# A change to a kernel

A Trainium2 kernel in raw Bass. Each change is traced through the code before it is run; then its result is given, and at the end why.

## The inputs

From the reference program:

~~~python
D_MODEL = 1024
BATCH = 1
SEQ = 256
DEPTH = 1
GRID_W = 64
CTX_LEN = 256
EPS = 1e-6
N_MOD = 6
D_HY = 512
HY_ORDER = 2
HY_BANDS = 16
HY_EMB = 1 + 2 * HY_BANDS
HY_FFN = 64
HY_DECAY_TARGET = 1e-2
HY_FAST_PCT = 0.3
HY_SLOW_PCT = 1.5
NA_HEADS = 8
HEAD_DIM = 64
D_NA = NA_HEADS * HEAD_DIM
WIN_ROWS = 8
WIN_COLS = 16
ROPE_THETA = 10000.0
NEG_INF = -1e30
PEER_HEADS = 8
PEER_N_KEYS = 128
PEER_N_EXPERTS = PEER_N_KEYS * PEER_N_KEYS
PEER_TOPK = 16
PEER_D_KEY = 256
PEER_D_HALF = PEER_D_KEY // 2
PEER_BLOCK = 128
COL_HY = 0
COL_Q = COL_HY + 3 * D_HY
COL_K = COL_Q + D_NA
COL_V = COL_K + D_NA
COL_G_HY = COL_V + D_NA
COL_G_NA = COL_G_HY + D_MODEL
N_PROJ = COL_G_NA + D_MODEL
DEPTH_2 = 2
N_HEADS = 8
HEAD_DIM_2 = 128
N_KV_HEADS = 2
Q_PER_KV = N_HEADS // N_KV_HEADS
ATTN_WIDTH = N_HEADS * HEAD_DIM_2
KV_WIDTH = N_KV_HEADS * HEAD_DIM_2
IDX_HEADS = 8
IDX_DIM = 64
TOPK_MAX = 256
Q_BLOCK = 128
ROPE_THETA_2 = 500000.0
ROPE_FRACTION = 4
SSD_EXPAND = 2
SSD_HEAD_DIM = 64
def setup_inputs(seed=0):
    out = dict(first_inputs(seed))
    for name, value in second_inputs(seed + 1).items():
        if name != "x":
            out[name + "_2"] = value
    return out
def setup_inputs(seed=0):
    import zlib
    import numpy as np
    out = dict(_drawn_inputs(seed))
    spreads = {}
    factors = {'q_norm_g': 5.428,
     'k_norm_g': 4.98,
     'na_rpb': 13.408,
     'ssd_conv_b_2': 4.934,
     'ssd_norm_w_2': 3.517,
     'ffn_conv_b_2': 5.364,
     'norm_final_w_2': 8.05,
     'hy_sin_freq': 3.373,
     'norm_ffn_w_2': 4.513}
    for name, (base, spread) in spreads.items():
        noise = np.random.default_rng([zlib.crc32(name.encode()), seed]).standard_normal(out[name].shape)
        drawn = base * np.exp(spread * noise) if base else spread * noise
        out[name] = jnp.asarray(drawn.astype(out[name].dtype))
    for name, factor in factors.items():
        out[name] = (out[name] * factor).astype(out[name].dtype)
    return out
~~~

## The kernel

This version passes the check below. Parts that the changes do not touch are left out, as marked.

~~~python
import math
from contextlib import ExitStack
import numpy as np
import concourse.bass as bass
from concourse import mybir
from concourse.alu_op_type import AluOpType as ALU
ACT = mybir.ActivationFunctionType
F32 = mybir.dt.float32
F32R = mybir.dt.float32r
I32 = mybir.dt.int32
U32 = mybir.dt.uint32
AX = mybir.AxisListType.X
P = 128
SEQ, D = 256, 1024
TT = SEQ // P
KD = D // P
# ... lines 17 to 19 left out
D_HY, NA_HEADS, HD = 512, 8, 64
# ... lines 21 to 30 left out
FT = FFN // P
# ... lines 32 to 40 left out
def chunked(w, nk, nn):
    K, N = w.shape
# ... lines 43 to 74 left out
def hyena_constants():
# ... lines 76 to 94 left out
    not0 = np.ones((P, 1))
    not0[0] = 0
    c["not_first"] = not0
    tt = np.linspace(0.0, 1.0, L, dtype=np.float32)[:, None]
    wv = (2.0 * math.pi / L) * np.arange(L, dtype=np.float32)[:, None]
    b = np.linspace(1e-4, BANDS - 1.0, BANDS, dtype=np.float32)[None, :]
# ... lines 101 to 107 stand in the diff
def pack(parts):
    at, where = 0, {}
    for n, v in parts.items():
        where[n] = (at, v.shape[1])
        at += v.shape[1]
    return np.ascontiguousarray(np.concatenate(list(parts.values()), 1), dtype=np.float32), where
def lay_out(i):
# ... lines 115 to 118 left out
    o["consts"], w_c = pack(shape_constants())
    o["hyc"], w_h = pack(hyena_constants())
    w_in, b_in = i["w_in"][0], i["b_in"][0]
    cols = {
        "c": np.stack([columns(i["c"][0]), columns(i["c_ctx"])], 2).reshape(P, -1),
        "g1n": columns(i["norm1_g"][0]), "g2n": columns(i["norm2_g"][0]),
        "b_ada": columns(i["b_ada"][0]), "b_hy": columns(b_in[: 3 * D_HY]),
        "cw": np.concatenate([columns(i["hy_conv_w"][0][j]) for j in range(3)], 1),
        "cb": columns(i["hy_conv_b"][0]),
# ... lines 128 to 156 left out
    bias = i["na_rpb"][0][:, dr[:, None, :, None], dc[None, :, None, :]].reshape(NA_HEADS, TT, P, SEQ)
# ... lines 158 to 187 left out
    o["w2_dn"] = np.stack([chunked(dn[l], 1, D) for l in range(LAYERS)])
    return {k: np.ascontiguousarray(v) for k, v in o.items()}, {"consts": w_c, "hyc": w_h, "cols": w_v, "hyw": w_w}
def psum_banks(order):
    bank, before, held, r = {}, {}, [0] * BANKS, 0
# ... lines 192 to 198 left out
        bank[(name, i)], before[(name, i)] = b, held[b]
        held[b] += 1
    return bank, before
def psum_order():
    g = []
    add = lambda name, n=1, first=0: g.extend((name, first + i) for i in range(n))
    def ada(ch):
        g.append(("ada", ch))
        if ch >= 1:
# ... lines 208 to 216 stand in the diff
        g.extend([("spec", 4 * o + i) for i in range(4)] + [("zqkv", 2 + 4 * o + i) for i in range(4)])
        g.extend([("conv", 4 * o + i) for i in range(4)])
        if o == 0:
            add("yrow", 2)
    add("naT", 8), add("nacT", 4)
    for h in range(NA_HEADS + 1):
        if h < NA_HEADS:
            g.extend([("nas", 2 * h), ("nas", 2 * h + 1)])
        if h >= 1:
            if h % 2 == 0:
                g.extend([("gate", h - 2), ("gate", h - 1)])
            g.extend([("nap", 2 * h - 2), ("nap", 2 * h - 1), ("nao", h - 1)])
    add("mix", 8), add("mT", 4), add("gb", 2), add("mT", 4, 4), add("wout", 4)
    add("hfT", KD)
    for q in range(4):
        for i in range(4):
            g.append(("pq", 4 * q + i))
            if 4 * q + i == 0:
                add("hfrow", 4)
        g.append(("ps", q))
# ... lines 237 to 239 left out
    for l in range(LAYERS):
# ... lines 241 to 247 left out
        add(L + "X", 8), add(L + "Brow", 1), add(L + "cb", 2)
        add(L + "st", 4)
        for i in range(0, SSD_G * TT, 2):
            if i:
                g.extend([(L + "y", i - 1), (L + "yo", i - 1)])
            g.extend([(L + "gate", i), (L + "gate", i + 1), (L + "y", i)])
        i = SSD_G * TT
        g.extend([(L + "y", i - 1), (L + "yo", i - 1)])
        add(L + "pa", 4), add(L + "yT", 16), add(L + "ps", 2), add(L + "mT", 4), add(L + "ps", 2, 2)
        add(L + "mT", 4, 4), add(L + "wo", 4)
        add(L + "fT", KD), add(L + "up", 2 * FT)
# ... lines 259 to 264 stand in the diff
def weight_order(turn):
    w = []
    def rows(name, out, n, groups, k_parts=4, l=None, first=0, split=True, width=CHUNK):
        for j in range(n):
            a, b = groups(j)
            for k in range(k_parts):
                ends = k == k_parts - 1
                w.append((name, l, first + j * k_parts + k, width, turn[(out, b)] + 1 if ends else turn[(out, a)],
                          ends, split))
    def features(name, out, n, l=None):
        w.extend((name, l, j, CHUNK, turn[(out, j)] + 1, True, True) for j in range(n))
    two = lambda j: (2 * j, 2 * j + 1)
    rows("w_ada", "ada", ADA_FIRST, lambda j: (j, j), split=False)
    features("w_in_hy", "zhy", 12)
    rows("w_in", "zqkv", 3, lambda j: ((0, 1), (2, 5), (6, 9))[j])
    for h in range(1, NA_HEADS + 1):
        for k in range(2):
            kp, c = 2 * ((h - 1) % 2) + k, (h - 1) // 2
            done = turn[("nap", 2 * h - 2)] if kp < 2 else turn[("gate", 2 * c)] if kp == 2 else turn[("gate", 2 * c + 1)] + 1
            w.append(("w_in", None, 12 + 4 * c + kp, CHUNK, done, kp == 3, True))
        w.extend(("w_adaT", None, DOTS_PER_HEAD * (h - 1) + i, CHUNK, turn[("nao", h - 1)] + 1, True, False)
# ... lines 286 to 316 left out
    def done(self, ins):
        self.n += 1
        ins.then_inc(self.steps, 1)
        self.last = (self.steps, self.n)
    def reaches(self, ins, sem, value):
        ins.then_inc(sem, 1)
        self.last = (sem, value)
    def settle(self):
        self.eng.wait_ge(*self.last)
def build(nc, d, where, out):
    ctx = ExitStack()
    sb = lambda n, cols, rows=P, dt=F32: ctx.enter_context(nc.sbuf_tensor(n, [rows, cols], dt))
# ... lines 329 to 342 left out
    w_lo = ctx.enter_context(nc.sbuf_tensor("w_lo", [P, SPLIT_RING, CHUNK], F32R))
# ... lines 344 to 348 left out
    consts, cols = sb("consts", n_c), sb("cols", n_v)
    dve_junk = sb("dve_junk", D)
    small = sb("small_values", 1024)
    ARENA = 24520
    arena = sb("arena", ARENA)
# ... lines 354 to 357 left out
    def V(name, j=0, n=1):
        a, _ = where["cols"][name]
        return cols[:, a + j:a + j + n]
    def area(at, *shape):
        n = int(np.prod(shape))
        assert at + n <= ARENA, (at, n)
        ap = arena[:, at:at + n]
        if len(shape) == 2:
            ap = ap.rearrange("p (a b) -> p a b", b=shape[1])
        if len(shape) == 3:
            ap = ap.rearrange("p (a b c) -> p a b c", b=shape[1], c=shape[2])
        return ap
    def sm(at, n):
        return small[:, at:at + n]
    ident, upto, ones, zeros = K("ident"), K("upto"), K("ones"), K("causal")[:, 0:P]
    ss, std, rinv = sm(0, 4), sm(4, 4), sm(8, 4)
    cT = sm(12, 16).rearrange("p (k v) -> p k v", v=2)
    adaT = sm(28, 32).rearrange("p (k v) -> p k v", v=2)
    mod_a = sm(92, 24).rearrange("p (s k) -> p s k", k=8)
    one_row = sm(116, 128)
    nsum, nstd, ninv = sm(244, 48), sm(292, 48), sm(340, 48)
    amax, asum, ainv = sm(388, 16), sm(404, 16), sm(420, 16)
    dt_s = sm(436, 64)
    adt = sm(500, 64)
    acs_s, last_s = sm(564, 64), sm(628, 32)
    eacs, dstate = sm(724, 64), sm(788, 32)
    negA = sm(820, 32)
    lnw = sm(852, 4)
    gsum, gstd, ginv = sm(856, 8), sm(864, 8), sm(872, 8)
# ... lines 387 to 392 stand in the diff
    def S(name):
        if name not in sems:
            sems[name] = ctx.enter_context(nc.semaphore(name))
        return sems[name]
# ... lines 397 to 434 left out
    def bank(name, i):
        return psum[:, bank_of[(name, i)], :]
    def wait_filled(eng, name, i):
        due(eng, name, i)
        eng.wait_ge(psum_filled, turn[(name, i)] + 1)
    def read_value(name, i):
        return bank_read[bank_of[(name, i)]], before_of[(name, i)] + 1
    def wait_read(eng, name, i):
        due(eng, name, i)
        eng.wait_ge(*read_value(name, i))
    hyc_n = sum(n for _, n in where["hyc"].values())
    hyw_n = sum(n for _, n in where["hyw"].values())
    A_K = hyc_n
    A_G = A_K + 5120
    A_R = A_G + 2048
    hyc = arena[:, 0:hyc_n]
    def HC(name):
        a, n = where["hyc"][name]
        return hyc[:, a:a + n]
    def HC3(name, n):
        return HC(name).rearrange("p (k n) -> p k n", n=n)
    def HW(name):
        a, n = where["hyw"][name]
        return arena[:, A_R + a:A_R + a + n]
    Kr = area(A_K, 2, 2, 512)
    Ki = area(A_K + 2048, 2, 2, 512)
    Kr0 = area(A_K + 4096, 2, 512)
    G = area(A_G, 2, D)
    A_F = A_R + hyw_n
    filt = area(A_F, 2, 4, 512)
    A_FT = A_F + 4096
    mlp_h = area(A_FT, SEQ)
# ... lines 467 to 473 stand in the diff
    modT = [area(A_F, KD, SEQ), area(A_F + 2048, KD, SEQ), area(6144, KD, SEQ)]
    ada_row = area(A_CTX + 2048, 2, 512)[0:2]
    zcT = area(A_R, 12, SEQ)
    qkv = area(A_R + 3072, TT, 1536)
# ... lines 478 to 484 stand in the diff
    tmp_a = dve_junk[:, 0:512]
    y1T = zcT[:, HY_T:2 * HY_T, :]
    HY_AT, NA_AT = KD, KD + HY_T
    qk_g = area(A_G, 2 * HD)
    rope_gc = area(A_G + 128, TT, 2, HD)
    rope_gs = area(A_G + 384, TT, 2, HD)
    na_sq = area(A_G + 640, TT, 512)
    naqT = area(5120, 8, SEQ)
    nakcT = area(7168, 4, SEQ)
    assert 8192 <= A_G
    nabias = area(A_M, 2, TT * SEQ)
    namask = area(A_M + 1024, TT * SEQ)
    nap = [area(A_M + 1536, 2, 512), area(0, 2, 512)]
    napT = area(A_M + 2560, 4, SEQ)
    bias_gate = [qkv[:, 1, 0:D], area(A_R + 8192, D)]
    def sig(n):
        return area(A_R + 512 * n, 512) if n < 6 else qkv[:, 0, 512 * (n - 6):512 * (n - 5)]
    merged = area(6144, TT, D)
    assert 6144 + 2048 <= A_G
# ... lines 504 to 565 left out
    cb = area(11008, 8, P)
# ... lines 567 to 579 left out
    final_w = area(12032, D)
    amax2, asum2, ainv2 = sm(12, 8), sm(20, 8), sm(28, 8)
    x64, u64, v64 = sm(40, 64), sm(104, 64), sm(168, 64)
    dtb, alog, dskip = sm(244, 64), sm(308, 64), sm(372, 64)
# ... lines 584 to 592 left out
    def row_b(name, a, n):
        return d[name][0:1, a:a + n].to_broadcast([P, n])
    block = ctx.enter_context(nc.Block())
    def finish(sp):
        for t in range(TT):
            sp.wait_ge(S("out_ready"), t + 1)
            sp.dma_start(out[:, t, :], x[:, t, :]).then_inc(S("out_stored"), 16)
# ... lines 600 to 608 stand in the diff
            if c >= RING:
                if c - RING in split_turn:
                    sp.wait_ge(*low_done(split_turn[c - RING]))
                else:
                    sp.wait_ge(*used(c - RING))
            src = d[name][i] if l is None else d[name][l, i]
            sp.dma_start(wring[:, c % RING, 0:n], src).then_inc(weights_in[c % RING], 16)
        finish(sp)
    @block.tensor
    def _(pe):
        state = {"turn": 0, "chunk": 0}
        def open_(name, i, early=False):
            if not early:
                assert turn[(name, i)] == state["turn"], (name, i, order[state["turn"]])
                state["turn"] += 1
            if before_of[(name, i)]:
                pe.wait_ge(bank_read[bank_of[(name, i)]], before_of[(name, i)])
            return bank(name, i)
        def close(ins):
            ins.then_inc(psum_filled, 1)
# ... lines 629 to 643 left out
        mm = lambda o, a, b, start, stop: nc.tensor.matmul(o, a, b, start=start, stop=stop, skip_group_check=True)
# ... lines 645 to 656 left out
        def rows_mm(o, a0, nk, t, w, n, start=True, stop=True, at=0):
            W = w[0].shape[-1] // nk
            part = lambda wt, k: w[wt is w_lo][:, k * W + at:k * W + at + n]
# ... lines 660 to 678 left out
        def feature_mm(name, l, out_, i, ready=None):
            w = take(name, l)
            o = open_(out_, i)
            part = lambda wt, k: w[wt is w_lo][:, k * P:(k + 1) * P]
            close(product(o[:, 0:SEQ], part, lambda at_, k: at_[:, k, :], 0, KD, False, True, True,
                          ready))
        def transposes(name, i, srcs):
            o = open_(name, i)
            for j, s in enumerate(srcs):
                n = s.shape[0]
                m = nc.tensor.transpose(o[0:s.shape[-1], j * n:(j + 1) * n], s, ident[0:n, 0:n])
            close(m)
        tile = lambda t: slice(t * P, (t + 1) * P)
        def ada_columns(ci):
            wait_read(pe, "ada", ci)
            o = open_("adaT", ci)
# ... lines 695 to 697 left out
            close(m)
        def ada(ch):
            o = open_("ada", ch)
            for kk in range(KD):
                if kk % 2 == 0:
                    w = take("w_ada")
                wk = w[:, kk % 2 * 512:kk % 2 * 512 + 512]
                m = mm(o[0:2, :], cT[:, kk, :], wk, kk == 0, kk == KD - 1)
                if kk % 2 and kk < KD - 1:
                    chunk_used(m)
# ... lines 708 to 719 stand in the diff
                pe.wait_ge(S("mlp_h"), i)
            rhs = HC("feats")[0:64, :] if i == 0 else mlp_h[0:64, :]
# ... lines 722 to 739 stand in the diff
                o = open_("dftf", 4 * o_ + i)
                f, kind = i % 2, i // 2
                for t in range(TT):
                    m = mm(o, HC3("dft_s" if kind else "dft_c", SEQ)[:, t, tile(f)],
                           filt[:, t, 2 * o_ + kind, :], t == 0, t == TT - 1)
                close(m)
            o = open_("nyq", o_)
# ... lines 747 to 762 stand in the diff
            for t in range(TT):
                wait_read(pe, "vrow" if o_ == 0 else "yrow", t)
            for i in range(4):
                f, kind = i // 2, i % 2
                o = open_("spec", 4 * o_ + i)
                for t in range(TT):
                    m = mm(o, HC3("dft_i" if kind else "dft_c", SEQ)[:, t, tile(f)], vrow[:, t, :],
                           t == 0, t == TT - 1)
                close(m)
            columns_of_rows("w_in", None, [("zqkv", 2 + 4 * o_ + n) for n in range(4)], [0, 0, KD, KD])
            pe.wait_ge(S("product_ready"), 2 * o_ + 2)
            for m_ in range(HY_T):
                o = open_("conv", 4 * o_ + m_)
                for f in range(2):
                    mm(o[:, 0:SEQ], prod_r[:, f, tile(m_)], HC3("idft_r", SEQ)[:, f, :], f == 0, False)
                    m = mm(o[:, 0:SEQ], prod_i[:, f, tile(m_)], HC3("idft_i", SEQ)[:, f, :], False, f == 1)
                close(m)
# ... lines 780 to 814 left out
        def half_gates(h):
            c, part = (h - 1) // 2, (h - 1) % 2
# ... lines 817 to 834 left out
        def gate_rows(name, first, part):
            pe.wait_ge(S("ada_cols"), part)
# ... lines 837 to 894 left out
        for l in range(LAYERS):
# ... lines 896 to 1014 left out
            for c in range(FT // 2 + 1):
# ... lines 1016 to 1019 left out
                if c == FT // 2:
                    pe.wait_ge(S("glu_ready"), FT * l + FT)
                    last_two = [take("w2_dn", l), take("w2_dn", l)]
                    for n in DOWN_ORDER:
# ... lines 1024 to 1028 left out
                        close(m)
# ... lines 1030 to 1035 left out
                                    at=512 * (n // 2))
                    chunk_used(m)
            state["turn"] += 4
    @block.scalar
    def _(act):
# ... lines 1041 to 1048 stand in the diff
                act.wait_ge(*used(split_chunks[n - SPLIT_RING]))
            if second_block <= c < second_block + SPLIT_RING:
                act.wait_ge(S("pair_used"), split_freed(n % SPLIT_RING * CHUNK))
            width = wplan[c][3]
# ... lines 1053 to 1057 left out
        def read_out(name, i, out_, in_, func=ACT.Copy, **kw):
            wait_filled(act, name, i)
            a.reaches(A(out_, in_, func, **kw), *read_value(name, i))
        def norm_std(n, srcs):
            for s_, v in enumerate(srcs):
                a.done(A(xs[:, s_ % TT, :], v, ACT.Square, accum_out=ss[:, s_:s_ + 1]))
                a.settle()
            a.reaches(A(std[:, 0:len(srcs)], ss[:, 0:len(srcs)], ACT.Sqrt, scale=1.0 / D, bias=K("epscol")),
                     S("std_ready"), n + 1)
        def norm_tiles(n, halves, ready):
            a.done(A(lnw[:, 0:1], K("epscol"), ACT.Sqrt))
            summed = []
            for i in halves:
# ... lines 1071 to 1074 left out
                part = ss[:, 2 + t:3 + t] if second else ss[:, t:t + 1]
                a.done(A(xs[:, t, half], x[:, t, half], ACT.Square, accum_out=part))
                a.settle()
                if second:
                    a.reaches(A(std[:, t:t + 1], part, ACT.Sqrt, scale=1.0 / D, bias=mean_half[:, t:t + 1]),
                             S("tile_std"), 2 * n + t + 1)
                else:
                    a.done(A(mean_half[:, t:t + 1], part, ACT.Identity, scale=1.0 / D, bias=K("epscol")))
                    summed.append(t)
        def queries_high():
            act.wait_ge(S("ada_cols"), 1)
            for k in range(KD):
                wait_filled(act, "hfT", k)
                a.reaches(A(a_hi[:, k, :], bank("hfT", k)[:, 0:SEQ], ACT.Identity, scale=mod_a[:, 2, k:k + 1],
                            bias=ada_col[:, 8 + k:9 + k]), S("modulated_hi"), 2 * KD + k + 1)
        def modulated_high(n):
            for k in range(KD):
                wait_read(act, ("hT0", "hcT")[n], k)
# ... lines 1093 to 1095 left out
        a.reaches(A(cT, V("c", 0, 16).rearrange("p (k v) -> p k v", v=2), ACT.Silu), S("c_ready"), 1)
        def ada_row_out(ch):
            if ch >= 2:
                wait_filled(act, "adaT", ch - 2)
# ... lines 1100 to 1121 stand in the diff
                wait_filled(act, "dftf", 4 * o_ + i)
                b_ = bank("dftf", 4 * o_ + i)
                if kind == 0 and f == 0:
                    a.done(A(Kr0[:, o_, :], b_, ACT.Copy))
                    a.settle()
                read_out("dftf", 4 * o_ + i, (Ki if kind else Kr)[:, o_, f, :], b_)
            read_out("nyq", o_, Kr0[0:1, o_, :], bank("nyq", o_)[0:1, :])
# ... lines 1129 to 1137 stand in the diff
            for t in range(TT):
                wait_read(act, "zqkv", 2 * part + t)
                a.reaches(A(na_sq[:, t, :], qkv[:, t, 512 * part:512 * part + 512], ACT.Square), S("na_squares"),
                          2 * part + t + 1)
        def norm_roots(part, at, n):
            act.wait_ge(S("na_sumsq"), part + 1)
            a.reaches(A(nstd[:, at:at + n], nsum[:, at:at + n], ACT.Sqrt, scale=1.0 / HD, bias=K("epscol")),
                      S("na_std"), part + 1)
# ... lines 1146 to 1148 left out
        for t in range(TT):
            read_out("yrow", t, vrow[:, t, :], bank("yrow", t))
# ... lines 1151 to 1155 left out
        for g in range(8):
            read_out("naT", g, naqT[:, g, :], bank("naT", g)[:, 0:SEQ])
# ... lines 1158 to 1167 left out
        for h in range(NA_HEADS + 1):
            if h < NA_HEADS:
                for t in range(TT):
# ... lines 1171 to 1174 left out
                    read_out("nas", 2 * h + t, nap[h % 2][:, t, :], bank("nas", 2 * h + t), ACT.Exp,
                             bias=amax[:, 2 * h + t:2 * h + t + 1],
# ... lines 1177 to 1232 left out
        for l in range(LAYERS):
# ... lines 1234 to 1350 left out
            for c in range(FT // 2):
                for m_ in range(4):
# ... lines 1353 to 1356 left out
                    a.reaches(A(conv_o[:, c % 2 * 4 + m_, :], bank(L + "up", n)[:, 0:SEQ], ACT.Identity,
                                bias=V(f"fcb{l}", col), scale=V(f"fcw{l}", 2 * 2 * FT + col)),
# ... lines 1359 to 1369 left out
    def _(dve):
        v = Progress(dve, S("vector_steps"))
        T = nc.vector
# ... lines 1373 to 1380 left out
        def readv(name, i, ins):
            v.reaches(ins, *read_value(name, i))
# ... lines 1383 to 1413 left out
        def queries_in():
# ... lines 1415 to 1419 left out
            for k in range(KD):
# ... lines 1421 to 1423 left out
                made.append(v.last)
# ... lines 1425 to 1427 left out
        def read_low(name, i, hi, lo, in_, scale=None):
            wait_filled(dve, name, i)
            dve.wait_ge(S("read_high"), hi_turn[(name, i)] + 1)
            if scale is None:
                ins = T.tensor_tensor(lo, in_, hi.bitcast(F32), ALU.subtract)
            else:
                ins = T.scalar_tensor_tensor(out=lo, in0=in_, scalar=scale, in1=hi.bitcast(F32), op0=ALU.mult,
                                             op1=ALU.subtract)
            readv(name, i, ins)
        def tt(o, a_, b_, op):
            v.done(T.tensor_tensor(o, a_, b_, op))
        def ts(o, a_, s1, s2, op0, op1=None):
            v.done(T.tensor_scalar(o, a_, s1, s2, op0, op1) if op1 is not None else
                   T.tensor_scalar(o, a_, s1, None, op0))
        def stt(o, a_, s_, b_, op0, op1):
# ... lines 1443 to 1448 stand in the diff
                adaT[:, 4 * ci:4 * ci + 4, :], bank("adaT", ci)[:, 0:8].rearrange("p (j v) -> p j v", v=2),
                V("b_ada", 4 * ci, 4).unsqueeze(2).to_broadcast([P, 4, 2]), ALU.add))
        for i in range(3):
            if i:
                ada_out(i - 1)
            wait_filled(dve, "mlp", i)
            readv("mlp", i, T.tensor_scalar(u, bank("mlp", i)[0:64, 0:SEQ], V(f"f{i + 1}b")[0:64, :],
                                            V("freq")[0:64, :], ALU.add, ALU.mult))
            v.settle()
            ts(kk, u, 1.0 / (2 * math.pi), MAGIC, ALU.mult, ALU.add)
            v.settle()
            ts(kk, kk, -MAGIC, None, ALU.add)
            for cc in (C1, C2_, C3):
                v.settle()
                stt(u, kk, -cc, u, ALU.mult, ALU.add)
            v.settle()
            v.reaches(T.tensor_scalar(u, u, 3.1415925, -3.1415925, ALU.min, ALU.max), S("mlp_arg"), i + 1)
        ada_out(2)
        dve.wait_ge(S("qk_g_in"), 16)
        ts(qk_g[:, 0:HD], qk_g[:, 0:HD], HD ** -0.5, None, ALU.mult)
        v.settle()
        for t in range(TT):
            for part in range(2):
                g_ = qk_g[:, HD * part:HD * part + HD]
                tt(rope_gc[:, t, part, :], K("rope_c")[:, HD * t:HD * t + HD], g_, ALU.mult)
                halves = lambda ap: ap.rearrange("p (f b e) -> p f b e", b=2, e=16)
                for ab in range(2):
# ... lines 1476 to 1524 stand in the diff
            wait_filled(dve, "zqkv", n)
            o = qkv[:, t, j * 512:(j + 1) * 512] if src == 0 else kvc[:, t, (j - 1) * 512:j * 512]
            readv("zqkv", n, T.tensor_tensor(o, bank("zqkv", n), bias_qkv[:, j * 512:(j + 1) * 512], ALU.add))
        for n in range(2):
            projected(n)
        def gated_parts(at_, value, gate, sem, n):
# ... lines 1531 to 1533 left out
            v.reaches(T.tensor_tensor(a_lo[:, at_, :], value, a_hi[:, at_, :].bitcast(F32), ALU.subtract), sem, n)
        heads = lambda ap: ap.rearrange("p (h e) -> p h e", e=HD)
        quarters = lambda ap: ap.rearrange("p (h f b e) -> p h f b e", f=2, b=2, e=16)
        def roped_rows(part):
            for t in range(TT):
                row, t2 = qkv[:, t, 512 * part:512 * part + 512], dve_junk[:, 0:512]
                tt(heads(na_sq[:, t, :]), heads(row), rope_gc[:, t, part:part + 1, :].to_broadcast([P, 8, HD]), ALU.mult)
                for ab in range(2):
                    gs = rope_gs[:, t, part, :].rearrange("p (f b e) -> p f b e", b=2, e=16)[:, :, ab, :]
                    tt(quarters(t2)[:, :, :, ab, :], quarters(row)[:, :, :, 1 - ab, :],
                       gs.unsqueeze(1).to_broadcast([P, 8, 2, 16]), ALU.mult)
# ... lines 1545 to 1587 left out
        for o_ in range(2):
# ... lines 1589 to 1678 left out
        v.reaches(T.scalar_tensor_tensor(out=mod_a[:, 2, :], in0=ada_col[:, 16:24], scalar=1.0, in1=V("g2n", 0, 8),
                                        op0=ALU.add, op1=ALU.mult), S("ada_cols"), 1)
        dve.wait_ge(S("sig_ready"), 8)
        for n in range(8):
# ... lines 1683 to 1688 left out
            else:
                readv("mix", n, T.tensor_tensor(sg, bank("mix", n), sg, ALU.mult))
                v.settle()
                ins = T.tensor_tensor(mg, mg, sg, ALU.add)
# ... lines 1693 to 1701 left out
        for n in range(4):
# ... lines 1703 to 1705 left out
            tmp = dve_junk[:, 512 * (n % 2):512 * (n % 2) + 512]
# ... lines 1707 to 1709 left out
            ins = T.tensor_tensor(xv, xv, tmp, ALU.add)
# ... lines 1711 to 1847 left out
        def conv_in(name, i, o, wcol, bcol, taps, stride, col):
# ... lines 1849 to 1851 left out
            for j in range(1, taps):
                v.settle()
                ins = T.scalar_tensor_tensor(out=o[:, j:SEQ], in0=ps[:, 0:SEQ - j],
# ... lines 1855 to 1860 left out
        for l in range(LAYERS):
# ... lines 1862 to 1892 left out
            def index_scores(t):
# ... lines 1894 to 1896 left out
                for h in range(IDX_HEADS):
# ... lines 1898 to 1901 left out
                    ins = T.scalar_tensor_tensor(out=sc, in0=bank(L + "is", b_)[:, at * n_keys:(at + 1) * n_keys],
# ... lines 1903 to 2004 left out
            for c in range(TT):
                wait_filled(dve, L + "cb", c)
                readv(L + "cb", c, T.tensor_tensor(cb[:, 4 * c:4 * c + 4, :],
                                                   bank(L + "cb", c).rearrange("p (g q) -> p g q", q=P),
                                                   bc(upto, 1, [P, 4, P]), ALU.mult))
            v.settle()
            def ssd_y(i):
# ... lines 2012 to 2015 left out
                if c:
                    wait_filled(dve, L + "yo", i)
                    tmp = yo_part
# ... lines 2019 to 2039 left out
            for t in range(TT):
                ins = T.tensor_tensor(X[:, t, :], X[:, t, :], zs[:, t, :], ALU.mult)
# ... lines 2042 to 2048 left out
            for t in range(TT):
                xg = X[:, t, :].rearrange("p (g e) -> p g e", e=512)
                ins = T.tensor_tensor(xg, xg, bc(ginv[:, 4 * t:4 * t + 4], 2, [P, 4, 512]), ALU.mult)
# ... lines 2052 to 2057 left out
            for n in range(8):
# ... lines 2059 to 2067 left out
                else:
                    readv(L + name, m_, T.tensor_tensor(sg, bank(L + name, m_), sg, ALU.mult))
                    v.settle()
                    ins = T.tensor_tensor(mg, mg, sg, ALU.add)
# ... lines 2072 to 2093 left out
            for c in range(FT // 2):
                for m_ in range(4):
# ... lines 2096 to 2099 left out
                    for j in (1, 2):
                        ins = T.scalar_tensor_tensor(out=o[:, j:SEQ], in0=ps[:, 0:SEQ - j],
# ... lines 2102 to 2123 left out
        for t in range(TT):
            dve.wait_ge(S("tile_std"), 4 * LAYERS + t + 1)
            v.done(T.reciprocal(rinv[:, t:t + 1], std[:, t:t + 1]))
            v.settle()
            v.reaches(T.scalar_tensor_tensor(out=x[:, t, :], in0=x[:, t, :], scalar=rinv[:, t:t + 1], in1=final_w,
# ... lines 2129 to 2134 stand in the diff
            if low_turn[n][0] != "pool":
                return
            pool.wait_ge(hi_ready, n + 1)
            width, r = wplan[c][3], n % SPLIT_RING
# ... lines 2139 to 2142 left out
            nc.gpsimd.tensor_tensor(w_lo[:, r, 0:half], wring[:, c % RING, 0:half],
                                    w_hi[:, r, 0:half].bitcast(F32), ALU.subtract)
            nc.gpsimd.tensor_tensor(w_lo[:, r, half:width], wring[:, c % RING, half:width],
                                    w_hi[:, r, half:width].bitcast(F32), ALU.subtract).then_inc(lo_ready, 1)
# ... lines 2147 to 2152 left out
        for h in range(NA_HEADS):
            if h == 1:
                wait_filled(pool, "naT", 7)
                pool.dma_start(dve_junk[:], row_b("c_row", 0, D)).then_inc(S("c_row_in"), 16)
# ... lines 2157 to 2190 left out
        pool.dma_start(final_w, row_b("final_w", 0, D)).then_inc(S("final_w_in"), 16)
        due(pool, f"L{LAYERS - 1}.dn", 3)
    ctx.close()
def kernel(**inputs):
    import concourse.bacc as bacc
    from concourse.bass_utils import run_bass_kernel_spmd
    arrays, where = lay_out(inputs)
# ... lines 2198 to 2204 left out
~~~

## The check

Each version is built for the chip and then run in the instruction-level simulator with its race detector on. The run must end, and the outputs must be finite and agree with the reference within bounds. A version can fail by a data race, a semaphore race, a deadlock, NaN or inf, wrong values, a read of memory that it has not written, or a refusal by the build. The simulator fills memory that was never written with NaN and refuses most reads of bytes that still belong to an earlier tile.

## Change 1, to the kernel above

~~~diff
--- before.py
+++ after.py
@@ -101,7 +101,7 @@
     feats = np.concatenate([tt, np.cos(b * wv), -np.sin(b * wv)], -1)
     ft = np.zeros((P, L))
     ft[: feats.shape[1]] = feats.T
-    c["feats"] = ft
+    c = {"feats": ft, **c}
     dl = np.abs(np.linspace(math.log(1e-2) / 1.5, math.log(1e-2) / 0.3, D_HY, dtype=np.float32))
     c["decay"] = tiles(np.exp(-tt.astype(np.float32) * dl))
     return {n: np.ascontiguousarray(v.reshape(P, -1), dtype=np.float32) for n, v in c.items()}
@@ -208,9 +208,10 @@
             g.append(("adaT", ch - 1))
     for i in range(3):
         ada(i), g.append(("mlp", i))
-    ada(3), add("filter", 8), g.append(("adaT", 3)), add("absum", 2)
+    ada(3), g.extend(("filter", i) for i in FILTER_ORDER), g.append(("adaT", 3))
     for o in range(2):
         g.extend([("dftf", 4 * o + i) for i in range(4)] + [("nyq", o)])
+    add("absum", 2)
     add("hT0", KD), add("hcT", KD)
     add("zhy", 12), add("zqkv", 2), add("vrow", 2)
     for o in range(2):
@@ -259,6 +260,7 @@
         g.extend((L + "dn", i) for i in DOWN_ORDER)
     return g
 DOWN_ORDER = (0, 2, 1, 3)
+FILTER_ORDER = [4 * t + 2 * o + j for o in range(2) for t in range(TT) for j in range(2)]
 ADA_FIRST, ADA_DOTS, DOTS_PER_HEAD, LATE_DOTS = 4, 32, 3, 8
 LATE_AFTER = [("mix", 1), ("mix", 3), ("mix", 5), ("mix", 7)] + [("mT", KD - 1)] * 4
 LATE_AT = [2, 4, 6, 8, 9, 10, 11, 12]
@@ -387,6 +389,7 @@
     wi_s = sm(880, 16)
     best8 = sm(896, 8)
     mean_half = sm(904, 2)
+    hy_bias, hy_first, hy_last = sm(908, 12), sm(920, 12), sm(932, 12)
     ada_sum = sm(968, ADA_DOTS)
     ada_col = sm(28, 64)[:, 32:64]
     sems = {}
@@ -467,7 +470,9 @@
     mlp_k = area(A_FT + 256, SEQ)
     mlp_u = area(A_FT + 512, SEQ)
     rnorm = area(A_FT + 1024, 2, 512)
-    fabs = area(A_FT + 2048, 2, 2, 512)
+    fabs = [[area(A_FT + 2048 + 1024 * t, 2 * 512) for t in range(TT)],
+            [area(A_G + 640, 2 * 512), area(A_FT + 6144, 2 * 512)]]
+    xs0 = area(A_R, TT, D)
     xs = area(A_FT + 2048, TT, D)
     A_CTX = A_FT + 4096
     xc = area(A_CTX, TT, D)
@@ -478,7 +483,6 @@
     kvc = area(A_R + 6144, TT, D)
     bias_qkv = area(A_R + 8192, 1536)
     A_M = A_R + 9728
-    zpre = area(A_M, 4, SEQ)
     vrow = area(A_M + 1024, TT, 512)
     prod_r = area(A_M, 2, 512)
     prod_i = area(A_M + 2048, 2, 512)
@@ -600,9 +604,11 @@
         sp.wait_ge(S("out_stored"), 16 * TT)
     @block.sync
     def _(sp):
-        sp.dma_start(consts[:], d["consts"]).then_inc(S("consts_in"), 16)
-        sp.dma_start(x[:], d["x"].rearrange("p (a b) -> p a b", b=D)).then_inc(S("x_in"), 16)
         for c, (name, l, i, n, *_) in enumerate(wplan):
+            if c == 4:
+                sp.dma_start(consts[:], d["consts"]).then_inc(S("consts_in"), 16)
+            if c == 4 * ADA_FIRST:
+                sp.dma_start(x[:], d["x"].rearrange("p (a b) -> p a b", b=D)).then_inc(S("x_in"), 16)
             if second_block <= c < second_block + RING:
                 sp.wait_ge(S("pair_used"), wring_freed(c % RING))
                 sp.wait_ge(S("pair_dot"), PICKS - 1)
@@ -708,12 +714,13 @@
             close(m)
             if ch >= 1:
                 ada_columns(ch - 1)
-        pe.wait_ge(S("consts_in"), 16)
         pe.wait_ge(S("c_ready"), 1)
         for i in range(3):
+            if i == 1:
+                pe.wait_ge(S("consts_in"), 16)
             ada(i)
             if i == 0:
-                pe.wait_ge(S("hyc_in"), 16)
+                pe.wait_ge(S("feats_in"), 16)
                 pe.wait_ge(S("hyw_in"), 16)
             o = open_("mlp", i)
             if i:
@@ -722,18 +729,13 @@
             close(mm(o[0:64, 0:SEQ], HW(f"f{i + 1}")[0:64, :], rhs, True, True))
         ada(3)
         pe.wait_ge(S("mlp_h"), 3)
-        for t in range(TT):
-            for j in range(4):
-                o = open_("filter", 4 * t + j)
-                close(mm(o, mlp_h[0:64, tile(t)], HW("f4")[0:64, j * 512:(j + 1) * 512], True, True))
+        pe.wait_ge(S("f4_in"), 16)
+        for i in FILTER_ORDER:
+            o = open_("filter", i)
+            t, j = i // 4, i % 4
+            close(mm(o, mlp_h[0:64, tile(t)], HW("f4")[0:64, j * 512:(j + 1) * 512], True, True))
         ada_columns(3)
-        for o_ in range(2):
-            o = open_("absum", o_)
-            pe.wait_ge(S("fabs_ready"), 2 * o_ + 2)
-            for t in range(TT):
-                for j in range(2):
-                    m = mm(o, ones, fabs[:, t, j, :], t + j == 0, t + j == 2)
-            close(m)
+        pe.wait_ge(S("hyc_in"), 16)
         for o_ in range(2):
             pe.wait_ge(S("filters_ready"), o_ + 1)
             for i in range(4):
@@ -747,16 +749,20 @@
             for t in range(TT):
                 m = mm(o[0:1, :], HC("alt")[:, t:t + 1], filt[:, t, 2 * o_, :], t == 0, t == TT - 1)
             close(m)
+        for o_ in range(2):
+            o = open_("absum", o_)
+            pe.wait_ge(S("abs_added"), o_ + 1)
+            close(mm(o, ones, rnorm[:, o_, :], True, True))
         pe.wait_ge(S("scaled"), 1)
         for k in range(KD):
-            transposes("hT0", k, [xs[:, t, tile(k)] for t in range(TT)])
+            transposes("hT0", k, [xs0[:, t, tile(k)] for t in range(TT)])
         for k in range(KD):
             transposes("hcT", k, [xc[:, t, tile(k)] for t in range(TT)])
         for m_ in range(12):
             feature_mm("w_in_hy", None, "zhy", m_, None if m_ else lambda k: pe.wait_ge(S("modulated_lo"), k + 1))
         columns_of_rows("w_in", None, [("zqkv", 0), ("zqkv", 1)], [0, 0])
         pe.wait_ge(S("modulated_lo"), 2 * KD)
-        pe.wait_ge(S("conv_done"), 4)
+        pe.wait_ge(S("conv_done"), 1)
         for t in range(TT):
             transposes("vrow", t, [zcT[:, m_, tile(t)] for m_ in range(HY_T)])
         for o_ in range(2):
@@ -1041,8 +1047,9 @@
         a = Progress(act, S("scalar_steps"))
         A = nc.scalar.activation
         act.dma_start(cols[:], d["cols"]).then_inc(S("cols_in"), 16)
-        act.dma_start(arena[:, A_R:A_R + hyw_n], d["hyw"]).then_inc(S("hyw_in"), 16)
-        act.dma_start(hyc, d["hyc"]).then_inc(S("hyc_in"), 16)
+        f4_at, feats_n = where["hyw"]["f4"][0], where["hyc"]["feats"][1]
+        act.dma_start(arena[:, A_R:A_R + f4_at], d["hyw"][:, 0:f4_at]).then_inc(S("hyw_in"), 16)
+        act.dma_start(hyc[:, 0:feats_n], d["hyc"][:, 0:feats_n]).then_inc(S("feats_in"), 16)
         def weights_high(n, c):
             act.wait_ge(weights_in[c % RING], 16 * (c // RING + 1))
             if n >= SPLIT_RING:
@@ -1100,22 +1107,22 @@
             read_out("ada", ch, ada_row[0:2, ch % 2, :], bank("ada", ch)[0:2, :])
         for i in range(3):
             ada_row_out(i)
+            if i == 0:
+                act.dma_start(arena[:, A_R + f4_at:A_R + hyw_n], d["hyw"][:, f4_at:hyw_n]).then_inc(S("f4_in"), 16)
+                act.dma_start(hyc[:, feats_n:hyc_n], d["hyc"][:, feats_n:hyc_n]).then_inc(S("hyc_in"), 16)
             act.wait_ge(S("mlp_arg"), i + 1)
             a.reaches(A(mlp_h[0:64, :], mlp_u[0:64, :], ACT.Sin), S("mlp_h"), i + 1)
         ada_row_out(3)
-        for t in range(TT):
-            for j in range(4):
-                wait_read(act, "filter", 4 * t + j)
-        for o_ in range(2):
-            if o_:
-                wait_filled(act, "absum", 0)
-            for t in range(TT):
-                a.reaches(A(fabs[:, t, :, :], filt[:, t, 2 * o_:2 * o_ + 2, :], ACT.Abs), S("fabs_ready"),
-                         2 * o_ + t + 1)
-        wait_filled(act, "absum", 1)
         act.wait_ge(S("x_in"), 16)
         act.wait_ge(S("ctx_in"), 16)
         norm_std(0, [x[:, 0, :], x[:, 1, :], xc[:, 0, :], xc[:, 1, :]])
+        for o_ in range(2):
+            if o_:
+                wait_filled(act, "adaT", 3)
+            for t in range(TT):
+                wait_read(act, "filter", 4 * t + 2 * o_ + 1)
+                a.reaches(A(fabs[o_][t], arena[:, A_F + (4 * t + 2 * o_) * 512:A_F + (4 * t + 2 * o_ + 2) * 512], ACT.Abs),
+                          S("fabs_ready"), 2 * o_ + t + 1)
         for o_ in range(2):
             for i in range(4):
                 f, kind = i % 2, i // 2
@@ -1129,9 +1136,9 @@
         modulated_high(0)
         modulated_high(1)
         for m_ in range(12):
-            if m_ >= 4:
-                act.wait_ge(S("conv_done"), m_ - 3)
-            read_out("zhy", m_, zpre[:, m_ % 4, :], bank("zhy", m_)[:, 0:SEQ], ACT.Identity, bias=V("b_hy", m_))
+            wait_filled(act, "zhy", m_)
+            a.reaches(A(zcT[:, m_, :], bank("zhy", m_)[:, 0:SEQ], ACT.Identity, bias=hy_bias[:, m_:m_ + 1],
+                        scale=V("cw", 12 + m_)), S("hy_first_tap"), m_ + 1)
         for t in range(TT):
             read_out("vrow", t, vrow[:, t, :], bank("vrow", t))
         def squares(part):
@@ -1443,6 +1450,15 @@
             v.done(T.scalar_tensor_tensor(out=o, in0=a_, scalar=s_, in1=b_, op0=op0, op1=op1))
         dve.wait_ge(S("cols_in"), 16)
         u, kk = mlp_u[0:64, :], mlp_k[0:64, :]
+        v.done(T.tensor_tensor(hy_first, V("cw", 0, 12), V("b_hy", 0, 12), ALU.mult))
+        v.done(T.tensor_tensor(hy_last, V("cw", 24, 12), V("b_hy", 0, 12), ALU.mult))
+        v.done(T.tensor_tensor(hy_bias, V("cw", 12, 12), V("b_hy", 0, 12), ALU.mult))
+        v.settle()
+        v.done(T.tensor_tensor(hy_bias, hy_bias, hy_first, ALU.add))
+        v.settle()
+        v.done(T.tensor_tensor(hy_bias, hy_bias, hy_last, ALU.add))
+        v.settle()
+        v.done(T.tensor_tensor(hy_bias, hy_bias, V("cb", 0, 12), ALU.add))
         def ada_out(ci):
             wait_filled(dve, "adaT", ci)
             readv("adaT", ci, T.tensor_tensor(
@@ -1476,49 +1492,73 @@
                     tt(halves(rope_gs[:, t, part, :])[:, :, ab, :], halves(K("rope_s")[:, HD * t:HD * t + HD])[:, :, ab, :],
                        halves(g_)[:, :, 1 - ab, :], ALU.mult)
         dve.wait_ge(S("hyc_in"), 16)
-        for t in range(TT):
-            for j in range(4):
-                wait_filled(dve, "filter", 4 * t + j)
-                readv("filter", 4 * t + j, T.tensor_tensor(filt[:, t, j, :], bank("filter", 4 * t + j),
-                                                           HC3("decay", 512)[:, t, :], ALU.mult))
-        ada_out(3)
-        for o_ in range(2):
+        def filters_in(o_):
+            for t in range(TT):
+                for j in (2 * o_, 2 * o_ + 1):
+                    wait_filled(dve, "filter", 4 * t + j)
+                    readv("filter", 4 * t + j, T.tensor_tensor(filt[:, t, j, :], bank("filter", 4 * t + j),
+                                                               HC3("decay", 512)[:, t, :], ALU.mult))
+        def even_and_odd(o_):
+            for t in range(TT):
+                fw, bw, part = filt[:, t, 2 * o_, :], filt[:, t, 2 * o_ + 1, :], dve_junk[:, 0:512]
+                dve.wait_ge(S("fabs_ready"), 2 * o_ + t + 1)
+                v.settle()
+                tt(bw, bw, fw, ALU.subtract)
+                v.settle()
+                if t == 0:
+                    stt(part, bw, HC("not_first"), fw, ALU.mult, ALU.add)
+                    v.settle()
+                    stt(fw, fw, HC("not_first"), part, ALU.mult, ALU.add)
+                else:
+                    v.reaches(T.scalar_tensor_tensor(out=fw, in0=fw, scalar=2.0, in1=bw, op0=ALU.mult, op1=ALU.add),
+                             S("filters_ready"), o_ + 1)
+        def absolutes(o_):
+            v.settle()
+            tt(fabs[o_][0], fabs[o_][0], fabs[o_][1], ALU.add)
+            v.settle()
+            v.reaches(T.tensor_tensor(rnorm[:, o_, :], fabs[o_][0][:, 0:512], fabs[o_][0][:, 512:1024], ALU.add),
+                     S("abs_added"), o_ + 1)
+        def spectra_scaled(o_):
             wait_filled(dve, "absum", o_)
             readv("absum", o_, T.reciprocal(rnorm[:, o_, :], bank("absum", o_)))
-            for t in range(TT):
-                fw, bw, tmp = filt[:, t, 2 * o_, :], filt[:, t, 2 * o_ + 1, :], dve_junk[:, t * 512:(t + 1) * 512]
-                v.settle()
-                if t == 0:
-                    stt(tmp, bw, HC("not_first"), fw, ALU.mult, ALU.add)
-                else:
-                    tt(tmp, bw, fw, ALU.add)
-                v.settle()
-                tt(bw, bw, fw, ALU.subtract)
-                v.settle()
-                tt(fw, tmp, rnorm[:, o_, :], ALU.mult)
-                ins = T.tensor_tensor(bw, bw, rnorm[:, o_, :], ALU.mult)
-                if t == TT - 1:
-                    v.reaches(ins, S("filters_ready"), o_ + 1)
-                else:
-                    v.done(ins)
+            wait_read(dve, "nyq", o_)
+            v.settle()
+            for spectrum in (Kr[:, o_, :, :], Ki[:, o_, :, :]):
+                tt(spectrum, spectrum, rnorm[:, o_:o_ + 1, :].to_broadcast([P, 2, 512]), ALU.mult)
+            tt(Kr0[:, o_, :], Kr0[:, o_, :], rnorm[:, o_, :], ALU.mult)
+        filters_in(0)
+        even_and_odd(0)
+        filters_in(1)
+        ada_out(3)
+        even_and_odd(1)
+        absolutes(0)
+        absolutes(1)
         norm_scale(0, [x[:, 0, :], x[:, 1, :], xc[:, 0, :], xc[:, 1, :]],
-                   [xs[:, 0, :], xs[:, 1, :], xc[:, 0, :], xc[:, 1, :]])
+                   [xs0[:, 0, :], xs0[:, 1, :], xc[:, 0, :], xc[:, 1, :]])
         v.settle()
         for c in range(2):
             stt(mod_a[:, c, :], adaT[:, 8:16, c], 1.0, V("g1n", 0, 8), ALU.add, ALU.mult)
         v.settle()
         modulated(0, "hT0", 0, [adaT[:, k, 0:1] for k in range(KD)])
         modulated(1, "hcT", 1, [adaT[:, k, 1:2] for k in range(KD)])
+        def edges(m0, m1):
+            v.settle()
+            tt(zcT[:, m0:m1, 0:1], zcT[:, m0:m1, 0:1], hy_first[:, m0:m1].unsqueeze(2), ALU.subtract)
+            v.reaches(T.tensor_tensor(zcT[:, m0:m1, SEQ - 1:SEQ], zcT[:, m0:m1, SEQ - 1:SEQ],
+                                      hy_last[:, m0:m1].unsqueeze(2), ALU.subtract), S("conv_done"), 1 + m0 // 4)
         for m_ in range(12):
-            wait_read(dve, "zhy", m_)
-            z, o = zpre[:, m_ % 4, :], zcT[:, m_, :]
-            ts(o, z, V("cw", 12 + m_), V("cb", m_), ALU.mult, ALU.add)
-            v.settle()
+            dve.wait_ge(S("hy_first_tap"), m_ + 1)
+            z, o = bank("zhy", m_)[:, 0:SEQ], zcT[:, m_, :]
             stt(o[:, 1:SEQ], z[:, 0:SEQ - 1], V("cw", m_), o[:, 1:SEQ], ALU.mult, ALU.add)
             v.settle()
-            v.reaches(T.scalar_tensor_tensor(out=o[:, 0:SEQ - 1], in0=z[:, 1:SEQ], scalar=V("cw", 24 + m_),
-                                            in1=o[:, 0:SEQ - 1], op0=ALU.mult, op1=ALU.add),
-                     S("conv_done"), m_ + 1)
+            readv("zhy", m_, T.scalar_tensor_tensor(out=o[:, 0:SEQ - 1], in0=z[:, 1:SEQ], scalar=V("cw", 24 + m_),
+                                                    in1=o[:, 0:SEQ - 1], op0=ALU.mult, op1=ALU.add))
+            if m_ == 3:
+                edges(0, 4)
+            if m_ in (5, 8):
+                spectra_scaled(m_ // 8)
+        edges(4, 12)
+        v.settle()
         dve.wait_ge(S("bias_qkv_in"), 16)
         def projected(n):
             j, src, t = (0, 0, n) if n < 2 else ((n - 2) // 4 + 1, (n - 2) // 2 % 2, n % 2)
@@ -2129,6 +2169,7 @@
                                             op0=ALU.mult, op1=ALU.mult), S("out_ready"), t + 1)
     @block.gpsimd
     def _(pool):
+        wait_filled(pool, "ada", 1)
         pool.dma_start(xc, d["ctx"].rearrange("p (a b) -> p a b", b=D)).then_inc(S("ctx_in"), 16)
         pool.dma_start(qk_g, row_b("qk_g", 0, 2 * HD)).then_inc(S("qk_g_in"), 16)
         def weights_low(n, c):
~~~

### Trace

**Step 1. Inventory, in diff order.**
- `feats` moves to the front of the hyc pack.
- `psum_order`: filters follow `FILTER_ORDER`; `absum` 0,1 move behind both dftf/nyq groups and just ahead of `hT0`.
- New small values `hy_bias`, `hy_first`, `hy_last` at 908, 920, 932.
- `fabs` becomes four 1024-wide areas; `xs0` is at A_R; `zpre` goes.
- SP: consts load at c == 4, x at c == 16.
- PE: moved waits, `FILTER_ORDER`, `absum` as one matmul on `rnorm` after dftf/nyq, transposes from `xs0`, `conv_done` 12-step count replaced by 1.
- ACT: hyw and hyc each split in two DMAs (`feats_in`, `f4_in`); `norm_std` before the Abs work; zhy writes `zcT` directly and signals `hy_first_tap`.
- DVE: folded biases, unnormalised filters, `absolutes`, `spectra_scaled` inside the zhy loop, `edges`.
- Pool: waits for `ada` 1 before the ctx load.

**Step 2. Pack and split loads.** Is `feats` covered by the first DMA? It is [128, 256] at offset 0 of hyc, and `hyc[:, 0:feats_n]` is 0:256. PE waits `feats_in` before mlp 0. `decay`, `not_first` and the DFT tables lie in 256:hyc_n; DVE waits `hyc_in` before `filters_in(0)`, and PE waits it before dftf 0. PE waits `f4_in` before filter 0. The packing order of hyw is left out; f4 after f1 to f3 is what the split needs. Nothing printed contradicts it.

**Step 3. Small values.** 908+12=920, 932+12=944, below `ada_sum` at 968; `mean_half` ends at 906. The writes follow `cols_in`, and each dependent add has a `v.settle()`. Disjoint.

**Step 4. SP order.** consts goes out at the top of c == 4. x goes out at c == 16, once chunk 15 is issued. Chunk 15 may need an earlier ring slot freed by PE's `ada` work, which needs `c_ready`, `consts_in`, `feats_in`, hyw and the mlp chain, none of which needs x. No cycle there. ACT's `K("epscol")` read in `norm_std` comes after `ada_row_out(3)`, which waits for `ada` 3; PE waited for `consts_in` before `ada` 1.

**Step 5. Arena overlaps.** With hyw at 3·64 + 2048 = 2240, A_F = A_R+2240 and A_FT = A_R+6336. `fabs[1][1]` at A_FT+6144 is exactly `ada_row` (A_CTX+2048). Its last reader is `ada_columns(3)`, and ACT has `wait_filled(act, "adaT", 3)` at o_ = 1 before writing. `fabs[0]` covers `xs`, whose Squares are settled inside `norm_std`. `xs0` covers f1 to f4; DVE writes it only after filter 7 was filled, hence after those matmuls. `fabs[1][0]` at A_G+640 ends at A_G+1664, clear of the rope tables that end at A_G+640. These hold.

**Step 6. Filter arithmetic.** In `even_and_odd`, bw becomes bw−fw. At t=0, `part` = (bw−fw)·nf + fw, then fw·nf + part: row 0 gives fw, the rest fw+bw, the same as before. At t=1, 2fw + (bw−fw) = fw+bw. The `fabs_ready` waits for 1, 2 and then 3, 4 precede the overwrites of what Abs reads. `absolutes` adds both tiles, then both halves; the `ones` matmul makes the same total. Scaling Kr, Ki and Kr0 per channel after a linear DFT matches scaling the filters. The values agree.

**Step 7. Abs reading two filter halves.** ACT waits only for the read of filter 4t+2o+1, while its input also covers 4t+2o. Both are DVE writes in that order, and the Trainium skill's PSUM page calls the VectorE queue strict FIFO. The later instruction's increment is therefore an adequate signal for both.

**Step 8. zhy and conv.** ACT writes `zcT[m]` = z·cw1 + hy_bias. DVE adds the shifted taps from PSUM; these carry no b_hy, and `edges` subtracts the missing end terms. Element 0 lacks tap 0 and element 255 lacks tap 2, so the corrections fit. `edges(0,4)` increments `conv_done` to 1 and `edges(4,12)` to 2; PE waits for 1. Other waits on `conv_done`, if any, are left out. ACT and DVE share the zhy bank, but DVE waits `hy_first_tap`, which increments when ACT finishes.

**Step 9. Who frees the absum banks, and when?** PE's new sequence is: ..., nyq 1, absum 0, absum 1, hT0 0..7, hcT 0..7, zhy 0..11. Every `open_` executes `pe.wait_ge(bank_read[...], before_of[...])`, so it stalls until all earlier holders of that bank were read. The only reader of absum is `readv("absum", o_, T.reciprocal(...))` in `spectra_scaled`, called at m_ = 5 for 0 and at m_ = 8 for 1. The old code read absum before `norm_scale`.

By hand, with eight banks in turn and absum 0 in bank b: absum 1 is b+1, hT0 0..5 are b+2..b+7, hT0 6 is b again. PE stops at hT0 6 until absum 0 is read. DVE has finished `absolutes` and `norm_scale` and is in `modulated(0, "hT0", ...)`, which needs hT0 k up to 7; its body is left out, but zhy 0 waits for `modulated_lo` 8 in any case. DVE reads absum 0 only after zhy 5, which PE issues after all of hT0 and hcT. This is a cycle: PE waits for DVE's absum read, and DVE waits for hT0 6 from PE. Fewer rotating banks would close it sooner.

**Step 10. Can the allocation escape?** The body of `psum_banks` is left out; it shows a rotating variable `r` and per-bank counts `held`. Escape requires absum to have banks that none of hT0, hcT and zhy 0..5 uses (zhy 0..8 for absum 1). The diff does not touch the function, and in the passing version absum was read promptly and needed no reservation. Entries opened early (`dn`) suggest reserved banks for those names, but nothing printed reserves absum. PSUM has eight banks per partition, so 22 entries before that read cannot dodge it under rotation.

**Step 11. rnorm against bias_qkv.** `bias_qkv` begins at A_R+8192 = A_FT+1856; `rnorm[:, 1, :]` spans A_FT+1536 to A_FT+2048, so 192 columns coincide. `rnorm` is now live until m_ = 8. The DMA that fills `bias_qkv` and its wait are left out; a wait that ends at hT0 or hcT would race with `spectra_scaled(1)`. This stays open, and lies behind step 9.

**Step 12. Weighing.** Filters, loads, edges and overlaps of fresh areas hold. The first fault met is the absum bank held across the hT0 transposes: under a rotating allocation it stops PE and DVE on every schedule. The possible `bias_qkv` race comes later. The reservation is the one hidden point that could overturn this. The forecast is a deadlock.

Verdict before the run: it deadlocks (chance of passing: 32 in 100).

### Result

The version deadlocked.

~~~text
DeadlockException: Deadlock detected!
simulate(): machine quiescent with 63 timeline(s) still parked — deadlock:
  core 0 I-101: parked on SemWait { wait: SyncWait { sync_type: semaphore, id: 117, ant_name: Some("weights_lo_ready"), wait_mode: sem_ge_imm, wait_value: Some(5), wait_reg: None }, receive_overhead_ns: 0 }
  core 0 I-11408: parked on SemWait { wait: SyncWait { sync_type: semaphore, id: 106, ant_name: Some("bank_read5"), wait_mode: sem_ge_imm, wait_value: Some(5), wait_reg: None }, receive_overhead_ns: 8 }
  core 0 I-1148: parked on SemWait { wait: SyncWait { sync_type: semaphore, id: 106, ant_name: Some("bank_read5"), wait_mode: sem_ge_imm, wait_value: Some(4), wait_reg: None }, receive_overhead_ns: 29 }
[cut]
~~~

## Trying a fix

Step 9 found it. In that order absum 0 is entry 29, bank 5's fourth holder, and hT0 6 is entry 37. The third line's bank_read5 >= 4 is PE opening hT0 6; the second line's >= 5 is a wait for hT0 6's read. First line: likely downstream.

~~~diff
--- before.py
+++ after.py
@@ -1534,4 +1534,6 @@
         absolutes(0)
         absolutes(1)
+        spectra_scaled(0)
+        spectra_scaled(1)
         norm_scale(0, [x[:, 0, :], x[:, 1, :], xc[:, 0, :], xc[:, 1, :]],
                    [xs0[:, 0, :], xs0[:, 1, :], xc[:, 0, :], xc[:, 1, :]])
@@ -1556,6 +1558,4 @@
             if m_ == 3:
                 edges(0, 4)
-            if m_ in (5, 8):
-                spectra_scaled(m_ // 8)
         edges(4, 12)
         v.settle()
~~~

Both absum banks are now read before norm_scale. The reads need only absolutes, dftf and nyq, none of which waits for scaled, so the cycle opens. Scaling here also ends rnorm's use before hT0, and so likely before the bias_qkv load of step 11, since xs once stood under it. Remaining risk: left-out waits on conv_done or on reused areas, and races the deadlock hid. A pass is more likely than not. Chance of passing: 76 in 100.

The patched version passed the check.

The run confirms that reading both absum banks before `norm_scale` opens the circle, with no second fault shown; the patched version was not run on a chip. The patch cures the fault but adds more order than the circle needs: moving the two `readv` calls alone would break it (not run). It gives up the spectrum scaling inside the zhy loop. That moving the scaling also avoids a clash with `bias_qkv` is a guess at left-out lines, not tested alone.

## Why change 1 failed

The deciding rule is in the printed `open_`: it waits until all `before_of` reads of its bank are done, so the only read of a PSUM result must not depend on the next use of that bank. Before the change, DVE read both absum banks ahead of `norm_scale`, and thus ahead of any need for hT0. A chip would hang too: the Trainium skill's page on debugging hangs lists unsatisfiable semaphore waits as a cause (not run).

The trace in hindsight. The forecast was right, by the real cause, and step 9 decided it. Step 10 rested on the left-out body of `psum_banks`; the counts in the message fit plain rotation over eight banks and settle that doubt.

Step 1 is false in "`conv_done` 12-step count replaced by 1": PE's wait went from 4 to 1, while the producer's count went from 12 to 2.

Step 2's place of f4 also rested on left-out lines. Step 11's doubt is not settled by these runs. The 192-column overlap recounts correctly, but in the patched version the last use of `rnorm` comes before `norm_scale`, so the run does not test a `rnorm` that lives into the zhy loop.

To carry over. When the sole read of a PSUM result is moved later in a kernel with rotating banks, count the turns from its fill to the next use of that bank, and check that the read does not depend on that use or on anything after it.
